# A change to a kernel

A Trainium2 kernel in Tile. Each change is traced through the code before it is run; then its result is given, and at the end why.

## The inputs

From the reference program:

~~~python
D_MODEL = 1024
BATCH = 1
SEQ = 512
DEPTH = 1
N_META = 16
D_FF = 2816
RET_HEADS = 4
RET_DK = 256
RET_DV = 512
RET_CHUNK = 128
ATT_HEADS = 8
ATT_DH = 128
IDX_HEADS = 8
IDX_DH = 64
TOPK_MAX = 256
DSA_QBLOCK = 32
ROPE_THETA = 10000.0
EPS = 1e-6
RET_QK = RET_HEADS * RET_DK
RET_V = RET_HEADS * RET_DV
ATT_W = ATT_HEADS * ATT_DH
IDX_Q = IDX_HEADS * IDX_DH
IN_SPLITS = (RET_QK, RET_QK, RET_V, RET_V, ATT_W, ATT_W, ATT_W, IDX_Q, IDX_DH, IDX_HEADS, D_MODEL, D_MODEL)
D_IN = sum(IN_SPLITS)
kernel_name = 'hybrid_retention_dsa_macaron'
_drawn_inputs = setup_inputs
def setup_inputs(seed: int = 0) -> dict:
    key = jax.random.key(seed)
    ks = jax.random.split(key, 16)
    f32 = jnp.float32
    def dense(k, fan_in, fan_out):
        return jax.random.normal(k, (DEPTH, fan_in, fan_out), f32) * fan_in ** -0.5
    def gain(k, shape):
        return 1.0 + 0.02 * jax.random.normal(k, shape, f32)
    return {
        'x': jax.random.normal(ks[0], (BATCH, SEQ, D_MODEL), f32),
        'meta_tokens': jax.random.normal(ks[1], (N_META, D_MODEL), f32),
        'ffn1_norm': gain(ks[2], (DEPTH, D_MODEL)),
        'ffn1_w_gate': dense(ks[3], D_MODEL, D_FF),
        'ffn1_w_up': dense(ks[4], D_MODEL, D_FF),
        'ffn1_w_down': dense(ks[5], D_FF, D_MODEL),
        'mix_norm': gain(ks[6], (DEPTH, D_MODEL)),
        'w_in': dense(ks[7], D_MODEL, D_IN),
        'w_ret_out': dense(ks[8], RET_V, D_MODEL),
        'w_att_out': dense(ks[9], ATT_W, D_MODEL),
        'w_mix_out': dense(ks[10], D_MODEL, D_MODEL),
        'ffn2_norm': gain(ks[11], (DEPTH, D_MODEL)),
        'ffn2_w_gate': dense(ks[12], D_MODEL, D_FF),
        'ffn2_w_up': dense(ks[13], D_MODEL, D_FF),
        'ffn2_w_down': dense(ks[14], D_FF, D_MODEL),
        'final_norm': gain(ks[15], (D_MODEL,)),
    }
def setup_inputs(seed=0):
    import zlib
    import numpy as np
    out = dict(_drawn_inputs(seed))
    spreads = {}
    factors = {'ffn1_norm': 5.001, 'mix_norm': 3.563, 'ffn2_norm': 7.467, 'final_norm': 2.86}
    for name, (base, spread) in spreads.items():
        noise = np.random.default_rng([zlib.crc32(name.encode()), seed]).standard_normal(out[name].shape)
        drawn = base * np.exp(spread * noise) if base else spread * noise
        out[name] = __import__('jax').numpy.asarray(drawn.astype(out[name].dtype))
    for name, factor in factors.items():
        out[name] = (out[name] * factor).astype(out[name].dtype)
    return out
~~~

## The kernel

This version passes the check below. Parts that the changes do not touch are left out, as marked.

~~~python
import math
from contextlib import ExitStack
import numpy as np
import concourse.bass as bass
import concourse.tile as tile
from concourse import mybir
from concourse.masks import make_identity
from concourse._compat import with_exitstack
F32 = mybir.dt.float32
F32R = mybir.dt.float32r
AF = mybir.ActivationFunctionType
ALU = mybir.AluOpType
PSUM = bass.MemoryType.PSUM
DRAM = bass.MemoryType.DRAM
P = 128
D = 1024
KD = D // P
S = 512
NM = 16
T = S + NM
TX = 576
WPAD = 64
# ... lines 23 to 26 left out
RH = 4
DK = 256
DV = 512
# ... lines 30 to 34 left out
EPS = 1e-6
NEG = -1.0e30
MARK = -3.0e38
OFF_RQ, OFF_RK, OFF_RV, OFF_RG = 0, 1024, 2048, 4096
OFF_AQ, OFF_AK, OFF_AV = 6144, 7168, 8192
OFF_IQ, OFF_IK, OFF_GR, OFF_GA = 9216, 9728, 9800, 10824
# ... lines 41 to 43 left out
def _constants():
    pos = np.arange(T, dtype=np.float32)
    rope = np.zeros((3, 2, P, T), np.float32)
    for i, d in enumerate((64, 128, 256)):
# ... lines 48 to 51 left out
        cos = np.tile(np.cos(ang), (reps, 1))
        sin = np.tile(np.sin(ang), (reps, 1))
        if d < 256:
            sign = np.where((np.arange(P) % d) < d // 2, -1.0, 1.0)
            sin = sin * sign[:, None]
# ... lines 57 to 68 left out
def kernel_body(ctx: ExitStack, tc: tile.TileContext, x, meta, g1, wg1, wu1, wd1, gm,
# ... lines 70 to 73 left out
    wg1, wu1, wd1, w_in = wg1[0], wu1[0], wd1[0], w_in[0]
    w_ro, w_ao, w_mo = w_ro[0], w_ao[0], w_mo[0]
    wg2, wu2, wd2 = wg2[0], wu2[0], wd2[0]
    ctx.enter_context(tc.manual_schedule(engines={mybir.EngineType.PE}))
    def pool(name, bufs=1, space=None, side=None):
# ... lines 79 to 82 left out
    cpool = ctx.enter_context(tc.tile_pool(name="cpool", bufs=1))
    xpool = ctx.enter_context(tc.tile_pool(name="xpool", bufs=1))
    wpool = ctx.enter_context(tc.tile_pool(name="wpool", bufs=2))
    dpool = ctx.enter_context(tc.tile_pool(name="dpool", bufs=1, space=DRAM))
    ident = cpool.tile([P, P], F32, name="ident")
    make_identity(nc, ident)
    ones = cpool.tile([P, 1], F32, name="ones")
    nc.gpsimd.memset(ones, 1.0)
    ones_r = cpool.tile([P, P], F32R, name="ones_r")
    nc.gpsimd.memset(ones_r.bitcast(F32), 1.0)
    mhalf = cpool.tile([P, 5], F32, name="mhalf")
    nc.gpsimd.memset(mhalf, -0.5)
    gains = cpool.tile([P, 3, KD], F32, name="gains")
    def split(src, hi, lo, eng=nc.vector):
# ... lines 97 to 104 left out
        raw = wpool.tile([P, 2048], F32, tag="raw", name="raw", bufs=2)
# ... lines 106 to 108 left out
    def split_w(v, eng=nc.vector):
        nk, n = v.shape[1], v.shape[2]
        hi = wpool.tile([P, 1024 + WPAD], F32R, tag="whi", name="whi", bufs=3)[:, w_at[0] :]
        lo = wpool.tile([P, 1024 + WPAD], F32R, tag="wlo", name="wlo", bufs=3)[:, w_at[0] :]
# ... lines 113 to 116 left out
    def mm3(outs, w, xs, nk, first=True, last=True, onto=False, between=()):
        wh, wl = w
        for k in range(nk):
            for at, do in between:
                if at == k:
                    do()
            xh, xl = xs(k)
            for i, (a, b) in enumerate(((wh, xh), (wh, xl), (wl, xh))):
                for o, sl in outs:
                    nc.tensor.matmul(o, a[:, k, :], b[:, sl], start=first and k == 0 and i == 0,
                                     stop=last and k == nk - 1 and i == 2, skip_group_check=onto)
# ... lines 128 to 133 left out
        def next(self):
            i = self.at
            self.at += 1
            j = i % self.step
            if j == 0:
                n = min(self.step, self.n - i) * P
                c = self.c0 + i * P
                self.raw = load_w(self.src[: self.nk * P, c : c + n], self.nk, n)
            return split_w(self.raw[:, :, j * P : (j + 1) * P])
    xs_now = {}
    def new_x(k, at=0):
        h = xpool.tile([P, TX], F32R, tag=f"xh{k}", name=f"xh{k}")[:, at : at + T]
        l = xpool.tile([P, TX], F32R, tag=f"xl{k}", name=f"xl{k}")[:, at : at + T]
        xs_now[k] = (h, l)
        return h, l
    def xs(k):
        return xs_now[k]
    REAL = slice(NM, T)
    LATE = slice(NM + P, T)
    NL = S - P
    def halves(t, cut=TH):
        a, b = t[:, 512 - cut : 512], t[:, 512 : 512 + T - cut]
        return [(a, slice(0, cut)), (b, slice(cut, T))], t[:, 512 - cut : 512 - cut + T]
    tp = {}
    def tmp():
# ... lines 159 to 172 stand in the diff
        r = sp.tile([P, 5], F32, tag="rcol", name="rcol", bufs=2)
        nc.gpsimd.tensor_tensor(r[:, :nb], ms[:, :nb], mhalf[:, :nb], ALU.pow)
        yield True
        yield True
        diag, hi, lo = (tmp() for _ in range(3))
        hi, lo = hi.bitcast(F32R), lo.bitcast(F32R)
        nc.vector.tensor_tensor(diag[:, :S].rearrange("p (b c) -> p b c", b=4),
                                ident.unsqueeze(1).to_broadcast([P, 4, P]),
                                r[:, :4].unsqueeze(2).to_broadcast([P, 4, P]), ALU.mult)
        if n > S:
            nc.vector.tensor_scalar(diag[:, S:n], ident[:, tail : tail + n - S], r[:, 4:5], None, ALU.mult)
        split(diag[:, :n], hi[:, :n], lo[:, :n])
        ps = psum()
        for c0 in range(0, n, S):
# ... lines 187 to 194 stand in the diff
        return -(-n // 64) * 64
    def add_square(h, ssum, first, tpool, n=T, bufs=2, eng=nc.gpsimd):
        if first:
            nc.scalar.activation(ssum[:, :n], h, AF.Square)
        else:
            sq = tpool.tile([P, wide(n)], F32, tag="sq", name="sq", bufs=bufs)
            nc.scalar.activation(sq[:, :n], h, AF.Square)
            eng.tensor_tensor(ssum[:, :n], ssum[:, :n], sq[:, :n], ALU.add)
    R = cpool.tile([P, T], F32, name="R", tag="R", bufs=2)
    R2 = cpool.tile([P, T], F32, name="R2", tag="R", bufs=2)
    ssum2 = cpool.tile([P, T], F32, name="ssum2", tag="ssum2")
    hd = dpool.tile([KD, P, S], F32, name="hd")
    vst = dpool.tile([6, P, 4, 4, P], F32, name="vst")
# ... lines 208 to 217 left out
    def in_two(src, hi, lo):
        nc.scalar.activation(hi, src, AF.Copy)
        return lambda: nc.vector.tensor_tensor(lo, src, hi.bitcast(F32), ALU.subtract)
    BUSY = {mybir.EngineType.PE, mybir.EngineType.Activation, mybir.EngineType.DVE}
    def steps_through(steps):
# ... lines 223 to 226 left out
        def upper(i):
            if i < len(steps):
# ... lines 229 to 231 left out
                hi, lo = (wpool.tile([P, 1024 + WPAD], F32R, tag=t, name=t, bufs=3)[:, at : at + n * c]
# ... lines 233 to 251 left out
    class Sevens:
# ... lines 253 to 256 left out
        def wsum(self):
            return self.sums.tile([P, 4 * self.n], F32, tag="wsum", name="wsum", bufs=2)
# ... lines 259 to 305 left out
        def moving(self, name):
# ... lines 307 to 309 left out
            k0, sl = {"B11": (0, self.one), "B21": (4, self.one), "B22": (4, self.two)}[name]
# ... lines 311 to 366 left out
        def pair_steps(self, f, soon):
            d, th = {}, self.th
            def take_gate(i, ps, other):
                if i == 0:
                    d["g"], d["st"] = self.room("g"), self.room("st")
                g, st = d["g"], d["st"]
# ... lines 373 to 380 left out
            def take_up(i, ps, other):
                if i == 0:
                    d["u"] = self.room("g")
                u, st = d["u"], d["st"]
                tiles = u.rearrange("p (a b) t -> p a (b t)", a=2)
# ... lines 386 to 402 left out
    def sm_tile(name):
        return mx["sm"].tile([P, S], F32, tag="sm", name=name)
    def mm_tile(name):
        return mx["mm"].tile([P, 1024], F32, tag="mm", name=name)
# ... lines 407 to 409 left out
    if True:
# ... lines 411 to 437 left out
        half = (slice(0, D // 2), slice(D // 2, D))
# ... lines 439 to 449 left out
        first_raw = [wpool.tile([P, 2048], F32, tag="raw", name="raw", bufs=2)[:, : KD * P]
                     .rearrange("p (k c) -> p k c", k=KD) for _ in range(2)]
        lo, hi = slice(0, 4), slice(4, 8)
        for cs, ks in zip(half, (lo, hi)):
# ... lines 454 to 502 left out
        sums = fp.tile([P, 5], F32, tag="sums", name="sums")
        nc.gpsimd.memset(sums, 1.0)
        junk = st_pool.tile([P, D], F32, tag="junk", name="junk")
        with tc.manual_schedule(engines={mybir.EngineType.PE, mybir.EngineType.Activation, mybir.EngineType.DVE}):
# ... lines 507 to 584 left out
        one, two = s1.one, s1.two
# ... lines 586 to 592 left out
        with tc.manual_schedule(engines=BUSY):
# ... lines 594 to 666 left out
        steps = down(0, 4, keep_sums)
# ... lines 668 to 676 left out
        first, second = slice(0, 2 * P), slice(2 * P, 4 * P)
# ... lines 678 to 685 left out
            dv["norm"] = rstd_steps(ssum2, T, D, R2, fp, lambda: mm_tile("psn"))
# ... lines 687 to 693 left out
        early = [(OFF_IQ + i * P, LATE) for i in range(4)] + [(OFF_IK, REAL)]
# ... lines 695 to 736 left out
                    outs, ps = halves(mm_tile("psrk"))
# ... lines 738 to 784 left out
        ret_k, ret_q = [], []
# ... lines 786 to 795 left out
        def rope_ops(at, cols):
            a, b = (p[0].bitcast(F32) for p in at)
            cs, sn = (t[:, cols] for t in tables)
# ... lines 799 to 816 left out
        class Values:
# ... lines 818 to 827 left out
            def sums(self, n, j):
# ... lines 829 to 867 left out
            def steps(self, nxt, beside):
# ... lines 869 to 923 left out
                ps = sm_tile("psgate")
# ... lines 925 to 937 left out
        with tc.manual_schedule(engines=BUSY):
# ... lines 939 to 965 left out
            for _ in range(3):
# ... lines 967 to 969 left out
            for _ in range(n_busy - 8):
                next(pipe)
            wss.close()
            sqp.append(sqs.enter_context(pool("sq", 1, side="right")))
            for _ in range(n_dense - n_busy - 4):
                next(pipe)
    w_at[0] = 0
    def rope_tables(i, mp):
        c = mp.tile([P, T], F32, tag="cos", name="cos", bufs=1)
        s = mp.tile([P, T], F32, tag="sin", name="sin", bufs=1)
# ... lines 980 to 986 stand in the diff
            lo, hi = slice(r, r + half), slice(r + half, r + 2 * half)
# ... lines 988 to 994 stand in the diff
        psw = sm_tile("psw")
        for j in range(1, 4):
            nc.tensor.transpose(psw[:, j * IH : (j + 1) * IH], iw[:, j * P : (j + 1) * P], ident[:IH, :IH])
        nc.scalar.activation(wt[:, 1:4, :], psw[:, IH : 4 * IH].rearrange("p (j h) -> p j h", h=IH),
                             AF.Copy, scale=float(np.float32(ID**-0.5) * np.float32(IH**-0.5)))
        for j in (3, 2, 1):
            n = P * (j + 1)
            for h0 in range(0, IH, 2):
                qh, ql = iqh[:, h0 // 2, :], iql[:, h0 // 2, :]
                qs = slice((j - 1) * P, j * P)
                pair = [sm_tile("pssc") for _ in range(2)]
                for i, (a, b) in enumerate(((qh, ikh), (qh, ikl), (ql, ikh))):
                    for ps, r in zip(pair, (0, 64)):
                        nc.tensor.matmul(ps[:, :n], a[r : r + 64, qs], b[r : r + 64, :n], start=i == 0, stop=i == 2)
                rels = [tmp() for _ in pair]
                for rel, ps in zip(rels, pair):
                    nc.scalar.activation(rel[:, :n], ps[:, :n], AF.Relu)
                for h, rel in enumerate(rels, h0):
                    nc.vector.scalar_tensor_tensor(
                        score[j], rel[:, :n], wt[:, j, h : h + 1],
                        caus[:, S - n :] if h == 0 else score[j], ALU.mult, ALU.add)
                yield
    def select_steps():
        for j in range(4):
            nc.gpsimd.memset(bias[j][:, :NM], 0.0)
        nc.gpsimd.tensor_copy(bias[0][:, NM:], caus[:, S - P :])
        for j in (3, 2, 1):
            for _ in range(TOPK // 8):
                top = bp.tile([P, 8], F32, tag="top", name="top", bufs=2)
                nc.vector.max(top, score[j])
                nc.vector.match_replace(score[j], top, score[j], MARK)
                yield
            nc.vector.tensor_scalar(bias[j][:, NM:], score[j], -2.0e38, NEG, ALU.is_gt, ALU.mult)
# ... lines 1028 to 1039 left out
        for r, part in ((0, 0), (32, 0), (64, 1)):
# ... lines 1041 to 1044 left out
        at = [32 * i for i in range(1, 3) if order[i] == "h"][0]
        nc.scalar.activation(t[at : at + NM], src, AF.Copy)
        at = 32 * order.index("l")
# ... lines 1048 to 1050 left out
    vr = {}
    def gate(cols, gp, tag="gate", wide=False):
        w = cols.next()
        ps = mm_tile("psgate")[:, :S] if wide else sm_tile("psgate")
        mm3([(ps, REAL)], w, xs, KD)
        t = gp.tile([P, S], F32, tag=tag, name="gate", bufs=2)
        nc.scalar.activation(t, ps, AF.Sigmoid)
        return t
    def gate_acc(c, t):
        nc.gpsimd.tensor_tensor(acc_r[c], acc_r[c], t, ALU.mult)
    def fetch_values(i, raw):
        nc.sync.dma_start(raw, vst[i].rearrange("p c b d -> p (c b d)"))
        return raw.rearrange("p (c t) -> p c t", c=4)
    def vraw():
        return vr["pool"].tile([P, 2048], F32, tag="vraw", name="vraw")
    if True:
# ... lines 1067 to 1082 stand in the diff
            nc.gpsimd.dma_start(iw, fs[64 : 64 + IH, 0, :])
            place_tails(0)
            nc.sync.dma_start(caus, causal)
            for i, t in enumerate((cos, sin)):
                nc.sync.dma_start(t, rope[2, i])
        def index_queries(i):
            late = slice(P, S)
            a, b = ia[:, :, :NL], ib[:, :, :NL]
            if i < 2:
                t, tb = ((a, cosi), (b, sini))[i]
                TT(t, t, tb[:, late].unsqueeze(1).to_broadcast([P, 4, NL]), ALU.mult)
            elif i == 2:
                TT(a, a, b, ALU.add)
                nc.scalar.activation(iqh, a, AF.Copy)
            else:
                TT(iql, a, iqh.bitcast(F32), ALU.subtract)
        def index_keys(i):
            a, b = ka[:64, :S], kb_[:64, :S]
            if i == 0:
                TT(a, a, cosi[:64], ALU.mult)
                TT(b, b, sini[:64], ALU.mult)
            elif i == 1:
                TT(a, a, b, ALU.add)
                for r in (0, 64):
                    nc.scalar.activation(ikh[r : r + 64], a, AF.Copy)
            else:
                for r in (0, 64):
                    TT(ikl[r : r + 64], a, ikh[r : r + 64].bitcast(F32), ALU.subtract)
        def new_decay(h):
            u = heads[h]["u"] = rt.tile([P, UW], F32, tag="u", name="u")
            nc.sync.dma_start(u, decay[h])
        def values_in(h):
            if not vr.get("parts"):
                vr["parts"] = [rt.tile([P, 4, S], F32R, tag=f"vo{i}", name="vo") for i in range(2)]
            parts, raw = vr["parts"], heads[h]["raw"]
            if h == 0:
                lows = [in_two(raw[c], *(p[:, c, :] for p in parts)) for c in range(4)]
            else:
                lows = [in_two(raw[:, c : c + 2], *(p[:, c : c + 2, :] for p in parts)) for c in (0, 2)]
            heads[h]["vs"] = [(parts[0][:, c, :], parts[1][:, c, :], tp["v"][:TR, c * P : (c + 1) * P]) for c in range(4)]
# ... lines 1123 to 1144 stand in the diff
            pss = []
            for kb in range(5):
                kn = P if kb < 4 else NM
                n = S - KQ[kb]
                ps = sm_tile("psst")
                ks = slice(kb * P, kb * P + kn)
                for k in range(2):
                    for i, (a, b) in enumerate(((rk[k][0], rq[k][0]), (rk[k][0], rq[k][1]), (rk[k][1], rq[k][0]))):
                        nc.tensor.matmul(ps[:kn, :n], a[:, ks], b[:, KQ[kb] :],
                                         start=k == 0 and i == 0, stop=k == 1 and i == 2)
                t = tmp()
                u0 = UB + NM + KQ[kb] - kb * P
                TT(t[:kn, :n], ps[:kn, :n], u[:kn, u0 : u0 + n], ALU.mult)
                low()
                if kb < 4:
                    ph = rt.tile([P, wide(n)], F32R, tag=f"ph{kb}", name="ph")[:, :n]
                    pl = rt.tile([P, wide(n)], F32R, tag=f"pl{kb}", name="pl")[:, :n]
                    low = in_two(t[:, :n], ph, pl)
                    prob.append((ph, pl))
                else:
                    split_rows(t[:NM, :NM], tp["p"][:, :NM], "hlh")
            heads[h]["prob"] = prob
        def weighted(ps, vb, prob):
            for kb in range(4):
                vh, vl = (part[:, kb * P : (kb + 1) * P] for part in vb[:2])
                ph, pl = prob[kb]
                for i, (a, b) in enumerate(((vh, ph), (vh, pl), (vl, ph))):
                    nc.tensor.matmul(ps[:, KQ[kb] :], a, b, start=kb == 0 and i == 0, stop=False)
            nc.tensor.matmul(ps[:, KQ[4] :], vb[2], tp["p"][:TR, :NM], start=False, stop=True)
        def weigh(h, c):
            d = heads[h]
            ps = sm_tile("pspv")
            weighted(ps, d["vs"][c], d["prob"])
            if c == 0:
                d["ssum"] = rt.tile([P, S], F32, tag="ossum", name="ossum")
            t = rt.tile([P, S], F32, tag="to", name="to", bufs=4)
            TT(t, ps, d["sg"][c], ALU.mult)
# ... lines 1182 to 1205 stand in the diff
                def pre():
                    if i % 2 == 0:
                        m = min(2, n - i) * width
                        raws[key, i] = load_w(src[: nk * P, c0 + i * width : c0 + i * width + m], nk, m)
                return pre, lambda: raws[key, i // 2 * 2][:, :, i % 2 * width : (i % 2 + 1) * width]
            return [one(i) for i in range(n)]
        picks = {}
        def pick(n):
            for _ in range(n):
                next(picks["steps"], None)
        def pair():
            next(picks["pairs"], None)
        def proj(name, sl, between, behind):
            def run(w, lower):
                if sl is None:
                    outs, ps = halves(mm_tile(name))
                else:
                    ps = sm_tile(name)
                    outs = [(ps, sl)]
                mm3(outs, w, xs, KD, between=between)
                lower()
                behind(ps)
            return run
        def steps_of(tiles_, runs):
# ... lines 1230 to 1273 stand in the diff
                    bring_index()
                    run0(w, lower)
                runs[0] = first
# ... lines 1277 to 1316 stand in the diff
                    if h == 0 and i == 0:
                        ixs.close()
                        ap = accs.enter_context(pool("acc", 1, side="right"))
                        acc_r.extend(ap.tile([P, S], F32, tag=f"accr{c}", name=f"accr{c}") for c in range(KD))
                        vr["pool"] = vrs.enter_context(pool("vraw", 1, side="right"))
                    if i == 0:
                        if h + 1 < RH:
                            new_decay(h + 1)
                            place_tails(h + 1)
                        n = (h + 1, 4)[h + 1 == RH]
                        raw = fetch_values(n, vraw())
                        if h + 1 < RH:
# ... lines 1329 to 1344 stand in the diff
                        else:
# ... lines 1346 to 1388 stand in the diff
            for _ in range(4):
                next(pipe)
        dense.close()
        later.close()
        tp["make"] = None
        sel = ExitStack()
        bp = sel.enter_context(pool("bp", 1, side="right"))
# ... lines 1396 to 1403 left out
        cosi, sini = (ix.tile([P, S], F32, tag=t, name=t) for t in ("cos", "sin"))
# ... lines 1405 to 1408 left out
        cos, sin = (rtab.tile([P, T], F32, tag=t, name=t) for t in ("cos", "sin"))
# ... lines 1410 to 1412 left out
        rt = rts.enter_context(pool("rt"))
        tp.update(pool=rt, bufs=4)
        gap(rt, 16)
        tails(rt, 64)
        ia, ib = (rt.tile([P, 4, S], F32, tag=f"vo{i}", name="ixs") for i in range(2))
        ka, kb_ = tmp(), tmp()
        with tc.manual_schedule(engines=BUSY):
            for _ in pipe:
                pass
            for _ in picks["steps"]:
                pass
        raw = vr["raw"]
        first_k, first_q, first_gate = first_kq
# ... lines 1426 to 1432 stand in the diff
    rtabs.close()
    f1s.close()
    gr = Cols(w_in, OFF_GR + 5 * P, KD - 5, step=1)
    ga = Cols(w_in, OFF_GA, KD, step=1)
    def gate_a(ps):
        mm3([(ps, REAL)], ga.next(), xs, KD)
        t = tp["pool"].tile([P, S], F32, tag="gate", name="gate", bufs=2)
        nc.scalar.activation(t, ps, AF.Sigmoid)
        return t
    with pool("ao") as ao:
        vo = [ao.tile([P, AH, S], F32R, tag=f"vo{i}", name="vo") for i in range(2)]
        ao_parts = [(vo[0][:, c, :], vo[1][:, c, :]) for c in range(AH)]
        with pool("at") as at:
            tp.update(pool=at, bufs=7)
            cos, sin = rope_tables(1, at)
            gap(at, 32)
            prob = []
            for j in range(4):
                wj = min(P * (j + 2), T)
# ... lines 1452 to 1454 left out
                prob.append(pj)
            tails(at, 48)
            cq, ck = (Cols(w_in, o_ + P, AH - 1, step=1) for o_ in (OFF_AQ, OFF_AK))
            scale = DH**-0.5
            def proj_q():
                w = cq.next()
# ... lines 1461 to 1468 stand in the diff
            def proj_k():
                w = ck.next()
# ... lines 1471 to 1478 stand in the diff
            def scores(q, k):
                for j in (2, 1, 0, 3):
                    n = NM + P * (j + 1)
                    qs = slice(j * P, (j + 1) * P)
                    if j < 3:
                        ps = sm_tile("psS")
                        outs = [(ps[:, : max(n, 256)], slice(0, max(n, 256)))]
                        sv = ps[:, :n]
                    else:
                        outs, sv = halves(mm_tile("psS3"))
                    for i, (a, b) in enumerate(((q[0], k[0]), (q[0], k[1]), (q[1], k[0]))):
                        for o_, sl in outs:
                            nc.tensor.matmul(o_, a[:, qs], b[:, sl], start=i == 0, stop=i == 2)
                    s = tmp()
# ... lines 1493 to 1500 left out
            def transpose_p():
                parts = []
                for kb in range(4):
# ... lines 1504 to 1508 left out
                    n = S - KQ[kb]
                    ph = at.tile([P, wide(n)], F32R, tag=f"pth{kb}", name="pth")[:, :n]
                    pl = at.tile([P, wide(n)], F32R, tag=f"ptl{kb}", name="ptl")[:, :n]
                    split(ps[:, KQ[kb] :], ph, pl)
                    parts.append((ph, pl))
                split_rows(ps[:NM, P - NM : P], tp["p"][:, :NM], "hlh")
                return parts
            def weigh_v(h, parts, v):
                ps = mm_tile("psao")[:, :S]
                weighted(ps, v, parts)
                split(ps, *ao_parts[h])
            def wide_gate():
                if gr.at < gr.n:
                    gate_acc(KD - gr.n + gr.at, gate(gr, at, wide=True))
                else:
# ... lines 1524 to 1534 stand in the diff
                if h == 0:
                    vs = split_values(raw, [v[:, :4, :] for v in vo])
                    raw = fetch_values(5, vraw())
                if more:
                    q, k = proj_q(), proj_k()
                else:
                    wide_gate()
                    wide_gate()
                pt = transpose_p()
                wide_gate()
# ... lines 1545 to 1581 left out
    s2.sums = ctx.enter_context(pool("sums2", 1))
    with pool("om") as ou:
# ... lines 1584 to 1611 left out
        norm = rstd_steps(ssum3, S, D, R3, ou, lambda: sm_tile("psn"))
# ... lines 1613 to 1622 left out
        for _ in norm:
# ... lines 1624 to 1627 left out
    R = R3
    mixps.close()
    with pool("hid2") as hidp, pool("f2ps", 8, PSUM) as f2ps, ExitStack() as later:
# ... lines 1631 to 1633 left out
        one, two = s2.one, s2.two
# ... lines 1635 to 1639 left out
        with tc.manual_schedule(engines=BUSY):
            psus = [tile_of(w, "psu")]
            w = split_w(raw0[:, :, P:])
            st = [s2.gate_of(ps0[i], ts[:, i, :], R) for i in range(2)]
# ... lines 1644 to 1649 left out
            pss = [tile_of(w, "psg")]
# ... lines 1651 to 1659 left out
            st = [s2.gate_of(pss[0], ts[:, 0, :], R)]
# ... lines 1661 to 1675 left out
        def down(f0, nf, n, taken_by):
            d = {}
            steps = []
            for at in range(n):
                c, k0 = divmod(at * 2, nf)
                def pre(at=at, c=c, k0=k0):
                    if at % 2 == 0:
                        d["raw"] = wpool.tile([P, 2048], F32, tag="raw", name="raw", bufs=2).rearrange("p (k c) -> p k c", k=4)
# ... lines 1684 to 1705 left out
        def finish(b, c):
            p, sums, hg = fin["p"], fin["sums"], fin["hg"]
            cs = slice(c * 512, (c + 1) * 512)
# ... lines 1709 to 1714 left out
            ms = p.tile([P, 2], F32, tag="fms", name="fms", bufs=4)
# ... lines 1716 to 1725 left out
        steps = down(0, 4, 4, keep)[0]
# ... lines 1727 to 1736 left out
        with tc.manual_schedule(engines=BUSY):
# ... lines 1738 to 1763 left out
        fin["sums"] = fp.tile([P, 4, 16], F32, tag="sums", name="sums")
        fin["hg"] = [fp.tile([P, D], F32, tag=f"hg{b}", name=f"hg{b}") for b in range(4)]
        for _ in pipe:
            pass
        f0 = groups[-1]
        raw = load_w(wd2[(f0 + 2) * P : (f0 + 6) * P, S:], 4, 512)
# ... lines 1770 to 1785 left out
def kernel(**inputs):
# ... lines 1787 to 1792 left out
    for name, a in given.items():
        arrays[f"in_{name}_dram"] = a
        args.append(nc.dram_tensor(f"in_{name}_dram", a.shape, mybir.dt.from_np(a.dtype), kind="ExternalInput").ap())
    for i, (shape, dtype) in enumerate(_OUTS):
        dt = mybir.dt.from_np(np.dtype(dtype))
        args.append(nc.dram_tensor(f"out_{i}_dram", shape, dt, kind="ExternalOutput").ap())
# ... lines 1799 to 1802 left out
~~~

## The check

Each version is built for the chip and then run in the instruction-level simulator with its race detector on. The run must end, and the outputs must be finite and agree with the reference within bounds. A version can fail by a data race, a semaphore race, a deadlock, NaN or inf, wrong values, a read of memory that it has not written, or a refusal by the build. The simulator fills memory that was never written with NaN and refuses most reads of bytes that still belong to an earlier tile. Tile gives a tile its slot at its first write; tiles of one tag take their slots in the order in which the code first writes them, while other ready work may be reordered; a deadlock over slots is found when the kernel is built. The race detector takes semaphore waits and drains, with what follows from them, as order. Queue order serves between TensorE's matmuls and transposes, except in the row-tile case below; on another engine it does not order a compute instruction's write after an earlier compute instruction's read, whatever the distance. It also counts as data races, when nothing orders them, two engines on one PSUM bank and 32-partition quadrant, reads included; two matmuls from different row tiles of one tiling mode into one bank and quadrant; and two Pool instructions in which different Q7 cores both read or both write the same 16 partitions, the cores being counted from each operand's start partition. A wait on an engine's compute instruction covers its earlier compute instructions. Most reads of SBUF or PSUM bytes last written under another tensor's name are refused, padding included.

## Change 1, to the kernel above

~~~diff
--- before.py
+++ after.py
@@ -159,14 +159,14 @@
         if tp.get("make"):
             return tp["make"]()
         return tp["pool"].tile([P, T], F32, tag="tmp", name="tmp", bufs=tp["bufs"])
-    def rstd_steps(ssum, n, dim, dst, sp, psum, late=False):
+    def rstd_steps(ssum, n, dim, dst, sp, psum):
         ends = [min(b * P, n - P) for b in range(-(-n // P))]
         nb = len(ends)
         col = psum()
         for b, t0 in enumerate(ends):
             nc.tensor.matmul(col[:, b : b + 1], ssum[:, t0 : t0 + P], ones, start=True, stop=True)
-        yield from rstd_of(col, n, dim, dst, sp, psum, P - (n - S), late)
-    def rstd_of(col, n, dim, dst, sp, psum, tail, late=False):
+        yield from rstd_of(col, n, dim, dst, sp, psum, P - (n - S))
+    def rstd_of(col, n, dim, dst, sp, psum, tail):
         nb = -(-n // P)
         ms = sp.tile([P, 5], F32, tag="ms", name="ms", bufs=2)
         nc.vector.tensor_scalar(ms[:, :nb], col[:, :nb], 1.0 / dim, EPS, ALU.mult, ALU.add)
@@ -187,8 +187,6 @@
             cs = slice(c0, min(c0 + S, n))
             for i, part in enumerate((hi, lo)):
                 nc.tensor.matmul(ps[:, cs], ones_r, part[:, cs], start=i == 0, stop=i == 1)
-        if late:
-            yield True
         nc.scalar.activation(dst, ps[:, :n], AF.Copy)
         yield False
     def wide(n):
@@ -980,7 +978,7 @@
         nc.scalar.dma_start(c, rope[i, 0])
         nc.scalar.dma_start(s, rope[i, 1])
         return c, s
-    def rope_swap(ps, cos, sin, half, n):
+    def rope_swap(ps, cos, sin, half, n, eng=nc.gpsimd):
         a, b = tmp(), tmp()
         av, bv = a[:, :n], b[:, :n]
         for r in range(0, P, 2 * half):
@@ -988,7 +986,7 @@
             nc.scalar.activation(bv[hi], ps[lo], AF.Copy)
             nc.scalar.activation(bv[lo], ps[hi], AF.Copy)
         nc.vector.tensor_tensor(av, ps, cos, ALU.mult)
-        nc.gpsimd.tensor_tensor(b[:, :n], b[:, :n], sin, ALU.mult)
+        eng.tensor_tensor(b[:, :n], b[:, :n], sin, ALU.mult)
         nc.vector.tensor_tensor(a[:, :n], a[:, :n], b[:, :n], ALU.add)
         return a[:, :n]
     def index_steps():
@@ -1067,16 +1065,16 @@
         TT = nc.vector.tensor_tensor
         heads = [dict(t=[], sg=[], o=[]) for _ in range(RH)]
         def bring_index():
+            new_decay(0)
+            heads[0]["raw"] = [rt.tile([P, S], F32, tag="to", name="vraw", bufs=4) for _ in range(4)]
+            for c in range(4):
+                nc.sync.dma_start(heads[0]["raw"][c], vst[0, :, c].rearrange("p b d -> p (b d)"))
             nc.sync.dma_start(ia[:, :, :NL], fq[:, :, :NL])
             for r in range(4):
                 o = r ^ 1
                 nc.gpsimd.dma_start(ib[32 * r : 32 * r + 32, :, :NL], fq[32 * o : 32 * o + 32, :, :NL])
             for i, t in enumerate((cosi, sini)):
                 nc.sync.dma_start(t, rope[0, i, :, REAL])
-            new_decay(0)
-            heads[0]["raw"] = [rt.tile([P, S], F32, tag="to", name="vraw", bufs=4) for _ in range(4)]
-            for c in range(4):
-                nc.sync.dma_start(heads[0]["raw"][c], vst[0, :, c].rearrange("p b d -> p (b d)"))
             nc.gpsimd.dma_start(ka[:64, :S], fs[:64, 0, :])
             for r in range(2):
                 nc.gpsimd.dma_start(kb_[32 * r : 32 * r + 32, :S], fs[32 * (1 - r) : 32 * (2 - r), 0, :])
@@ -1123,22 +1121,30 @@
             for low in lows:
                 low()
         def rope_pieces(pa, pb, cs, sn, n, at):
-            d = {}
-            def new(i):
-                d[i] = tmp()[:, :n]
-                return d[i]
-            def first():
-                TT(new(0), pa, cs, ALU.mult)
-                TT(new(1), pb, sn, ALU.mult)
-                TT(d[0], d[0], d[1], ALU.subtract)
-                d["low"] = in_two(d[0], *at[0])
-            def second():
-                TT(new(2), pb, cs, ALU.mult)
-                TT(new(3), pa, sn, ALU.mult)
-                d["low"]()
-                TT(d[2], d[2], d[3], ALU.add)
-                d["low"] = in_two(d[2], *at[1])
-            return first, second, lambda: d["low"]()
+            def new(a, b):
+                t = tmp()[:, :n]
+                TT(t, a, b, ALU.mult)
+                return t
+            a = new(pa, cs)
+            yield
+            b = new(pb, sn)
+            yield
+            TT(a, a, b, ALU.subtract)
+            low = in_two(a, *at[0])
+            yield
+            a = new(pb, cs)
+            yield
+            b = new(pa, sn)
+            yield
+            low()
+            TT(a, a, b, ALU.add)
+            low = in_two(a, *at[1])
+            yield
+            low()
+            yield
+        def some(steps_, n):
+            for _ in range(n):
+                next(steps_)
         def decayed(h):
             rq, rk, u = ret_q, ret_k, heads[h]["u"]
             prob, low = [], lambda: None
@@ -1182,24 +1188,42 @@
             add_square(ps, d["ssum"], c == 0, rt, S, 1, nc.vector)
             d["t"].append(t)
         def silu(h, ps):
-            sg = rt.tile([P, S], F32, tag="sg", name="sg", bufs=2)
+            sg = rt.tile([P, S], F32, tag="sg", name="sg", bufs=4)
             nc.scalar.activation(sg, ps, AF.Silu)
             heads[h]["sg"].append(sg)
-        def norm_start(h):
+        def norm_sums(h):
             d = heads[h]
+            col = sm_tile("psn")
+            for b in range(4):
+                nc.tensor.matmul(col[:, b : b + 1], d["ssum"][:, b * P : (b + 1) * P], ones, start=True, stop=True)
+            ms = rt.tile([P, 5], F32, tag="ms", name="ms", bufs=2)
+            nc.vector.tensor_scalar(ms[:, :4], col[:, :4], 1.0 / DV, EPS, ALU.mult, ALU.add)
+            r = d["rcol"] = rt.tile([P, 5], F32, tag="rcol", name="rcol", bufs=2)
+            nc.gpsimd.tensor_tensor(r[:, :4], ms[:, :4], mhalf[:, :4], ALU.pow)
+        def norm_diag(h):
+            d = heads[h]
+            diag = tmp()[:, :S]
+            d["diag"] = hi, lo = [tmp()[:, :S].bitcast(F32R) for _ in range(2)]
+            TT(diag.rearrange("p (b c) -> p b c", b=4), ident.unsqueeze(1).to_broadcast([P, 4, P]),
+               d["rcol"][:, :4].unsqueeze(2).to_broadcast([P, 4, P]), ALU.mult)
+            return in_two(diag, hi, lo)
+        def norm_all(h):
+            d = heads[h]
+            ps = sm_tile("psn")
+            for i, part in enumerate(d["diag"]):
+                nc.tensor.matmul(ps, ones_r, part, start=i == 0, stop=i == 1)
             d["rn"] = rt.tile([P, S], F32, tag="rn", name="rn")
-            d["norm"] = rstd_steps(d["ssum"], S, DV, d["rn"], rt, lambda: sm_tile("psn"), True)
-            next(d["norm"])
-            next(d["norm"])
-        def normed_parts(h):
-            d, low = heads[h], lambda: None
-            for c in range(4):
-                TT(d["t"][c], d["t"][c], d["rn"], ALU.mult)
+            nc.scalar.activation(d["rn"], ps, AF.Copy)
+        def normed_parts(h, c):
+            d = heads[h]
+            TT(d["t"][c], d["t"][c], d["rn"], ALU.mult)
+            o = tuple(p[:, c, :] for p in vr["parts"])
+            d["o"].append(o)
+            return in_two(d["t"][c], *o)
+        def two_normed_parts(h, c):
+            lows = [normed_parts(h, c + i) for i in range(2)]
+            for low in lows:
                 low()
-                o = tuple(p[:, c, :] for p in vr["parts"])
-                low = in_two(d["t"][c], *o)
-                d["o"].append(o)
-            low()
         raws = {}
         def tiles(key, src, c0, n, nk=KD, width=P):
             def one(i):
@@ -1230,44 +1254,51 @@
             return [(*t, r, 0) for t, r in zip(tiles_, runs)]
         THREE = ((2, pair), (4, pair), (7, pair))
         def gates_of(h):
+            p = h - 1
             def behind_0(ps):
                 silu(h, ps)
+                if h:
+                    low = norm_diag(p)
+                    if h > 1:
+                        pick(1)
+                    low()
+            def behind_1(ps):
+                silu(h, ps)
                 if h == 0:
+                    decayed(0)
                     index_queries(0)
+                else:
+                    two_normed_parts(p, 0)
+            def behind_2(ps):
+                silu(h, ps)
+                if h == 0:
                     index_queries(1)
+                    index_queries(2)
                 else:
-                    pick(1)
-            def behind_1(ps):
+                    two_normed_parts(p, 2)
+            def behind_3(ps):
+                silu(h, ps)
                 if h == 0:
-                    index_queries(2)
-                    silu(0, ps)
-                    decayed(0)
                     index_queries(3)
+                    values_in(0)
+                    picks["pairs"] = index_steps()
+                    picks["steps"] = select_steps()
+                elif h == 1:
+                    for _ in picks["pairs"]:
+                        pass
                 else:
-                    values_in(h)
-                    pick(1)
-                    silu(h, ps)
-                    weigh(h, 0)
-            def behind_2(ps):
-                if h == 0:
-                    values_in(0)
-                    weigh(0, 0)
-                    silu(0, ps)
-                    for i in range(3):
-                        index_keys(i)
-                else:
-                    pick(2)
-                    silu(h, ps)
-                    weigh(h, 1)
-            def behind_3(ps):
-                if h == 0:
-                    picks["pairs"] = index_steps()
-                    weigh(0, 1)
-                else:
-                    pick(2)
-                silu(h, ps)
-                weigh(h, 2)
-            runs = [proj("psrg", REAL, (), b) for b in (behind_0, behind_1, behind_2, behind_3)]
+                    if h == RH - 1:
+                        weigh(h, 0)
+                    pick(3)
+            sums, spread = (6, lambda: norm_sums(p)), (4, lambda: norm_all(p))
+            inside = [()] * 4
+            if h == 1:
+                inside = [((1, pair), (4, pair), sums), ((1, pair), spread, (6, pair)), ((1, pair), (4, pair), (6, pair)),
+                          ((1, pair), (3, pair), (6, pair))]
+            elif h:
+                some_picks = (3, lambda: pick(1))
+                inside = [(sums,), (spread,), (some_picks,), (some_picks,)]
+            runs = [proj("psrg", REAL, i, b) for i, b in zip(inside, (behind_0, behind_1, behind_2, behind_3))]
             if h == 0:
                 run0 = runs[0]
                 def first(w, lower):
@@ -1277,40 +1308,31 @@
             return steps_of(tiles(("rg", h), w_in, OFF_RG + h * DV, 4), runs)
         def queries_keys(h):
             pss, p = {}, h - 1
-            one = h == 1
-            ropes = {}
+            ropes = heads[h]["ropes"] = {}
             def q0(ps):
                 pss["qa"] = ps
-                if not one:
-                    pick(2)
-                weigh(p, 3)
+                if h == 1:
+                    index_keys(0)
+                    index_keys(1)
+                weigh(p, 0)
+                if h == 1:
+                    index_keys(2)
             def q1(ps):
                 pss["qb"] = ps
-                if not one:
-                    pick(3)
-                norm_start(p)
+                ropes["q"] = rope_pieces(pss["qa"], ps, cos[:, REAL], sin[:, REAL], S, ret_q)
+                some(ropes["q"], 5)
+                weigh(p, 1)
             def k0(ps):
                 pss["ka"] = ps
-                next(heads[p]["norm"])
-                ropes["q"] = rope_pieces(pss["qa"], pss["qb"], cos[:, REAL], sin[:, REAL], S, ret_q)
-                ropes["q"][0]()
-                ropes["q"][1]()
-                next(heads[p]["norm"])
+                some(ropes["q"], 1)
+                weigh(p, 2)
+                some(ropes["q"], 1)
             def k1(ps):
-                pss["kb"] = ps
-                ropes["q"][2]()
-                normed_parts(p)
-                ropes["k"] = rope_pieces(pss["ka"], pss["kb"], cos, sin, T, ret_k)
-                if one:
-                    for _ in picks["pairs"]:
-                        pass
-                    picks["steps"] = select_steps()
-            heads[h]["ropes"] = ropes
-            st = steps_of(tiles(("rq", h), w_in, OFF_RQ + h * DK, 2),
-                          [proj("psrq", REAL, THREE if one else (), q0), proj("psrq", REAL, THREE if one else (), q1)])
-            st += steps_of(tiles(("rk", h), w_in, OFF_RK + h * DK, 2),
-                           [proj("psrk", None, THREE if one else (), k0), proj("psrk", None, THREE if one else (), k1)])
-            return st
+                ropes["k"] = rope_pieces(pss["ka"], ps, cos, sin, T, ret_k)
+                weigh(p, 3)
+            inside = ((3, pair), (6, pair)) if h == 1 else ()
+            return (steps_of(tiles(("rq", h), w_in, OFF_RQ + h * DK, 2), [proj("psrq", REAL, (), q0), proj("psrq", REAL, (), q1)])
+                    + steps_of(tiles(("rk", h), w_in, OFF_RK + h * DK, 2), [proj("psrk", None, (), k0), proj("psrk", None, inside, k1)]))
         def outputs(h, beside):
             def step(i):
                 def run(w, lower):
@@ -1329,16 +1351,13 @@
                             heads[h + 1]["raw"] = raw
                         else:
                             vr["raw"] = raw
-                    pss = []
                     for j in range(2):
                         ps = sm_tile("psro")
                         mm3([(ps, slice(0, S))], [t[:, :, j * P : (j + 1) * P] for t in w],
                             lambda k: heads[h]["o"][k], DV // P)
-                        pss.append(ps)
                         if j == 0:
                             lower()
                             beside(i)
-                    for j, ps in enumerate(pss):
                         a = acc_r[2 * i + j]
                         if h == 0:
                             nc.scalar.activation(a, ps, AF.Copy)
@@ -1346,43 +1365,47 @@
                             TT(a, ps, a, ALU.add)
                     if i == 3 and h + 1 < RH:
                         decayed(h + 1)
+                        values_in(h + 1)
                 return run
             return steps_of(tiles(("ro", h), w_ro[h * DV : (h + 1) * DV, :], 0, 4, DV // P, 2 * P), [step(i) for i in range(4)])
         def beside_outputs(h):
             def beside(i):
                 if i < 3:
-                    heads[h + 1]["ropes"]["k"][i]()
-                else:
-                    pick(1)
+                    some(heads[h + 1]["ropes"]["k"], (3, 3, 1)[i])
+                pick(2 if h == 0 and i == 2 else 1)
             return beside
         last_gates, first_kq = [], []
         def keep_gate(ps):
-            t = rt.tile([P, S], F32, tag="sg", name="gate", bufs=2)
+            t = rt.tile([P, S], F32, tag="sg", name="gate", bufs=4)
             nc.scalar.activation(t, ps, AF.Sigmoid)
             last_gates.append(t)
+        p = RH - 1
         def last_0(ps):
-            pick(3)
-            weigh(RH - 1, 3)
             keep_gate(ps)
+            weigh(p, 1)
+            weigh(p, 2)
         def last_1(ps):
-            pick(3)
             keep_gate(ps)
-            norm_start(RH - 1)
+            weigh(p, 3)
+            pick(2)
         def last_2(ps):
             first_kq.append(ps)
-            next(heads[RH - 1]["norm"])
-            pick(2)
-            next(heads[RH - 1]["norm"])
+            low = norm_diag(p)
+            pick(1)
+            low()
         def last_3(ps):
             first_kq.append(ps)
-            normed_parts(RH - 1)
+            two_normed_parts(p, 0)
+            two_normed_parts(p, 2)
         more = gates_of(0)
         for h in range(1, RH):
-            more += queries_keys(h) + outputs(h - 1, beside_outputs(h - 1)) + gates_of(h)
+            gates = gates_of(h)
+            n = 4 - (h == p)
+            more += queries_keys(h) + gates[:n] + outputs(h - 1, beside_outputs(h - 1)) + gates[n:]
         more += steps_of(tiles("gr", w_in, OFF_GR + 2 * P, 2), [proj("psgate", REAL, (), last_0), proj("psgate", REAL, (), last_1)])
-        more += steps_of(tiles("ak", w_in, OFF_AK, 1), [proj("psak", None, (), last_2)])
-        more += steps_of(tiles("aq", w_in, OFF_AQ, 1), [proj("psaq", REAL, (), last_3)])
-        more += outputs(RH - 1, lambda i: pick(2))
+        more += steps_of(tiles("ak", w_in, OFF_AK, 1), [proj("psak", None, ((4, lambda: norm_sums(p)),), last_2)])
+        more += steps_of(tiles("aq", w_in, OFF_AQ, 1), [proj("psaq", REAL, ((3, lambda: norm_all(p)),), last_3)])
+        more += outputs(p, lambda i: pick(2))
         more += steps_of(tiles("gr4", w_in, OFF_GR + 4 * P, 1), [proj("psgate", REAL, (), first_kq.append)])
         steps += more
         with tc.manual_schedule(engines=BUSY):
@@ -1426,7 +1449,7 @@
         for c, t in enumerate(last_gates):
             gate_acc(2 + c, t)
         for c in range(2):
-            t = rt.tile([P, S], F32, tag="sg", name="gate", bufs=2)
+            t = rt.tile([P, S], F32, tag="sg", name="gate", bufs=4)
             nc.scalar.dma_start(t, gd[c])
             gate_acc(c, t)
         rts.close()
@@ -1461,8 +1484,8 @@
                 ps = sm_tile("psaq")
                 mm3([(ps, REAL)], w, xs, KD)
                 return rope_q(ps)
-            def rope_q(ps):
-                y = rope_swap(ps, cos[:, REAL], sin[:, REAL], 64, S)
+            def rope_q(ps, eng=nc.gpsimd):
+                y = rope_swap(ps, cos[:, REAL], sin[:, REAL], 64, S, eng)
                 q = [at.tile([P, S], F32R, tag=f"aq{i}", name="aq") for i in range(2)]
                 split(y, q[0], q[1])
                 return q
@@ -1471,8 +1494,8 @@
                 parts, ps = halves(mm_tile("psak"))
                 mm3(parts, w, xs, KD)
                 return rope_k(ps)
-            def rope_k(ps):
-                y = rope_swap(ps, cos, sin, 64, T)
+            def rope_k(ps, eng=nc.gpsimd):
+                y = rope_swap(ps, cos, sin, 64, T, eng)
                 k = [at.tile([P, TX], F32R, tag=f"ak{i}", name="ak")[:, :T] for i in range(2)]
                 split(y, k[0], k[1])
                 return k
@@ -1524,11 +1547,16 @@
                     t = gate_a(mm_tile("psga")[:, :S])
                     nc.sync.dma_start(gd[KD + ga.at - 1], t)
             place_tails(4)
-            k, q = rope_k(first_k), rope_q(first_q)
-            t = at.tile([P, S], F32, tag="gate", name="gate", bufs=2)
-            nc.scalar.activation(t, first_gate, AF.Sigmoid)
-            gate_acc(4, t)
-            wide_gate()
+            with tc.manual_schedule(engines=BUSY):
+                w = gr.next()
+                k, q = rope_k(first_k, nc.vector), rope_q(first_q, nc.vector)
+                t, t5 = (at.tile([P, S], F32, tag="gate", name="gate", bufs=2) for _ in range(2))
+                nc.scalar.activation(t, first_gate, AF.Sigmoid)
+                gate_acc(4, t)
+                ps = mm_tile("psgate")[:, :S]
+                mm3([(ps, REAL)], w, xs, KD)
+                nc.scalar.activation(t5, ps, AF.Sigmoid)
+                gate_acc(5, t5)
             for h in range(AH):
                 more = h + 1 < AH
                 scores(q, k)
~~~

### Trace

1. Hunks in the diff's order.
- `rstd_steps`, `rstd_of`: the `late` argument and its extra yield go.
- `rope_swap`: the engine of the sin product becomes a parameter.
- `bring_index`: `new_decay(0)` and the four "to" loads move ahead of the index loads.
- `rope_pieces`: a generator with seven yields, tag "tmp"; `some` steps it.
- `silu`: tag "sg" grows from 2 to 4 buffers (+4096 bytes per partition). `norm_start` splits into `norm_sums`, `norm_diag` and `norm_all`; `normed_parts` works per column.
- `gates_of`, `queries_keys`, `outputs`, `beside_outputs`, `last_*`: the order of weighing, norms, picks and pairs changes. Outputs of h-1 now follow gates of h.
- `keep_gate` and the last "sg" loads get 4 buffers.
- `rope_q`, `rope_k` take an engine; the attention opening goes under BUSY, with acc 5's gate inline.

2. `late`: do visible callers still fit? `rstd_steps(ssum2, T, D, R2, fp, ...)` and `rstd_steps(ssum3, S, D, R3, ou, ...)` pass six arguments, so both bind. The only visible user of `True` was the removed `norm_start`.

3. `rope_pieces` yields: product, product, subtract, product, product, add, low, which is 7. For q: 5 in `q1`, then 1 and 1 in `k0`. For k: (3, 3, 1). Each sums to 7, so `next(steps_)` never raises StopIteration.

4. "tmp" has 4 slots. Can the lists of the manual engines jam?
- Head 0: `ka` and `kb_` hold 2 until `index_keys(2)` in `q0` of h=1. `decayed(0)` in `behind_1` keeps at most two `t` live, since `low()` of the previous kb follows the next `TT(t...)`. 2+2=4.
- `q1`, after five steps: old a (awaiting `low()`), new a, new b: 3. `ka`, `kb_` were released in `q0`.
- Gates of h=1: `norm_diag` holds diag, hi, lo: 3; `low()` frees diag. Projection 1 runs a pair at k=1 (2 rels) beside hi and lo: 4. `spread` at k=4 reads hi and lo, then the pair at k=6 needs 2.
- The k rope inside outputs peaks at 3, and hi/lo are gone by then.
No trip exceeds four.

5. Pairs: three j times four h0 gives 12 yields. Calls: 2 in `k1`, then 2, 2, 3, 3 inside the gates of h=1: 12. `ikh` and `ikl` are written in `q0`, before the first pair. `behind_3` of h=1 exhausts the generator, and `ixs.close()` in outputs(0) comes after those gates. The first `pick` is in `beside(0)` of outputs(0), after the scores are complete. Its `caus` read falls after `ixs.close()`; in the earlier order the first pick, at i=3 of outputs(0), also fell after that close.

6. `vo0`/`vo1`: `ia`, `ib` share these tags with the value parts.
- `behind_3` of head 0 runs `index_queries(3)`, the last read of `ia`, then `values_in(0)`, the first write of the parts. The slot passes in order.
- Later: `weigh(h, 0..3)` reads the parts; `two_normed_parts(h, 0)` and `(h, 2)` overwrite them after `weigh(h,3)`; outputs(h) reads them; `values_in(h+1)` writes only after the j loop of step 3. Cross-engine waits are generated from these tile accesses.

7. "to", "sg", "ossum", "u".
- Head 0 raw takes four "to" slots. `values_in(0)` finishes before `weigh(0,0)` in `q0`.
- Middle head 1: t tiles are made in `queries_keys(2)`, normed in gates(2), used up before `weigh(2,0)`.
- Head 3: its gates split 3+1, so `weigh(3,0)` follows outputs(2), where `decayed(3)` and `values_in(3)` run. Head 2's t were normed in gates 1 and 2 of h=3, and its ossum was summed in gate 0.
- "sg": four silus per head, read by the four weighs before the next head's first silu. At the end `weigh(3,0)` frees one before `keep_gate` in `last_0`, and two more go before `last_1`. The final loads need two beside two kept gates: 4.
- `new_decay(h+1)` follows `decayed(h)`. `place_tails(h+1)` follows `weigh(h,3)`.

8. Norm data: `norm_sums` at k=6 reads ssum after `weigh(p,3)` in `k1`. All of ms[:, :4] and rcol[:, :4] is written before `norm_diag` reads it. The diagonal fills 4 × 128 = 512 columns; in_two writes hi on ScalarE and lo on VectorE before `norm_all`. Head 3 runs sums in "psak" at k=4, diagonal in `last_2`, spread in "psaq" at k=3. In order, with `1.0 / DV` and EPS kept.

9. PSUM. Both "psrk" tiles stay live across the gates. Does any mm tile arrive between? "psrg", "psn", "psst", "pspv", "psro" are all sm tiles; the next mm tile is after the k rope is finished. For sm, gates of h=1 hold psrg plus two pssc, with psn evacuated at once: at most 4. The earlier queries had qa, psrq and two pssc, also 4. In `q1` qa, qb and pspv make 3. Two engines reading one pspv bank go through tile tracking, which the language serializes per bank.

10. "raw" has 2 buffers. For h=3 gate 3 reads the pair loaded at i=2, held across outputs(2). Loads come as G2, O0, O2. O2 needs a slot while G2 is held: it takes O0's, freed by the splits of output tiles 0 and 1, which need nothing loaded after O2. Would a strict rotation jam it? Slots come from a free pool, and `decayed(0)` already passed two held `ka`, `kb_` slots. The next load then waits for G2 or O2, both freed by earlier work. The pipe's lookahead is left out, but the dependency is acyclic whatever it is.

11. Attention opening: `gr.next()` makes gr.at 1; acc index 8-3+0=5 matches `gate_acc(5, t5)`, so the next `wide_gate` gets 6. Tags "gate" (2) hold t and t5. first_k is one mm tile and is read by `rope_k` before "psgate". `first_kq` gets psak, psaq, gr4 in that order, matching the unpack. VectorE multiplying SBUF b by sin is legal; the copies that fill b are tracked writers.

12. Space: "sg" adds 4096 bytes per partition; the rt total cannot be formed from the printed lines. Closures: `p = RH - 1` is not rebound in any printed line before the pipe ends.

13. Weighing: no printed line breaks order, slots or values. The riskiest new access is gate 3's read of the raw tile held across outputs(2); it closes with O0's release feeding O2. The remaining doubts are the unseen space sum and pipe depth. The forecast is a pass; failing that, a build refusal for space or a slot deadlock.

Verdict before the run: it passes the check (chance of passing: 80 in 100).

### Result

The version passed the check. It also gave the right result on a Trainium2 chip.

## Why change 1 passed

A near version deadlocked:

~~~text
DeadlockException: Deadlock detected!
Tile raw_6449 (needed by I-6450, InstDMACopy from kernel.py::107) is waiting for a slot of tag 'raw' (without tag= or offset=, a tile's tag is its name) of pool 'wpool' (bufs=2); all of that tag's slots are held by raw_6152, raw_6318.
Tile vo_6307 (needed by I-6309, InstActivation from kernel.py::217) is waiting for a slot of tag 'vo0' of pool 'rt' (bufs=1); all of that tag's slots are held by ixs_6146.
Tile u_7536 (needed by I-7537, InstDMACopy from kernel.py::1111) is waiting for a slot of tag 'u' (without tag= or offset=, a tile's tag is its name) of pool 'rt' (bufs=1); all of that tag's slots are held by u_6763.
[cut]
~~~

From that version to this one (the hunks that bear on the fault; 7 others are left out):

~~~diff
--- before.py
+++ after.py
@@ -1251,45 +1255,49 @@
         THREE = ((2, pair), (4, pair), (7, pair))
         def gates_of(h):
+            p = h - 1
             def behind_0(ps):
                 silu(h, ps)
-                if h > 1:
-                    pick(2)
+                if h:
+                    low = norm_diag(p)
+                    if h > 1:
+                        pick(1)
+                    low()
             def behind_1(ps):
+                silu(h, ps)
                 if h == 0:
-                    silu(0, ps)
                     decayed(0)
-                    values_in(0)
                     index_queries(0)
                 else:
-                    values_in(h)
-                    pick(3 if h > 1 else 1)
-                    silu(h, ps)
-                    weigh(h, 0)
+                    two_normed_parts(p, 0)
             def behind_2(ps):
+                silu(h, ps)
                 if h == 0:
-                    weigh(0, 0)
-                    silu(0, ps)
                     index_queries(1)
                     index_queries(2)
                 else:
-                    pick(2 if h > 1 else 1)
-                    silu(h, ps)
-                    weigh(h, 1)
+                    two_normed_parts(p, 2)
             def behind_3(ps):
+                silu(h, ps)
                 if h == 0:
-                    weigh(0, 1)
-                    silu(0, ps)
                     index_queries(3)
-                    index_keys(0)
-                    index_keys(1)
-                    weigh(0, 2)
-                    index_keys(2)
+                    values_in(0)
                     picks["pairs"] = index_steps()
                     picks["steps"] = select_steps()
+                elif h == 1:
+                    for _ in picks["pairs"]:
+                        pass
                 else:
-                    pick(2)
-                    silu(h, ps)
-                    weigh(h, 2)
-            runs = [proj("psrg", REAL, ((4, pair),) if h == 1 else (), b) for b in (behind_0, behind_1, behind_2, behind_3)]
+                    if h == RH - 1:
+                        weigh(h, 0)
+                    pick(3)
+            sums, spread = (6, lambda: norm_sums(p)), (4, lambda: norm_all(p))
+            inside = [()] * 4
+            if h == 1:
+                inside = [((1, pair), (4, pair), sums), ((1, pair), spread, (6, pair)), ((1, pair), (4, pair), (6, pair)),
+                          ((1, pair), (3, pair), (6, pair))]
+            elif h:
+                some_picks = (3, lambda: pick(1))
+                inside = [(sums,), (spread,), (some_picks,), (some_picks,)]
+            runs = [proj("psrg", REAL, i, b) for i, b in zip(inside, (behind_0, behind_1, behind_2, behind_3))]
             if h == 0:
                 run0 = runs[0]
~~~

The riskiest spot is the single slot of tag "vo0". `ia, ib = (rt.tile([P, 4, S], F32, tag=f"vo{i}", name="ixs") ...)` and the value parts of `values_in` share it and the one slot of "vo1". The engines run in written order under `manual_schedule(engines=BUSY)`, so the parts must be first written after the last read of `ia`. In this version `behind_3` of head 0 has `index_queries(3)`, whose `TT(iql, a, ...)` is that last read, and then `values_in(0)`.

The near version called `values_in(0)` in `behind_1`, directly before `index_queries(0)`, with steps 1 to 3 later still. Its copies into the parts waited for `ia` to be released, while the reads of `ia` stood behind them: VectorE's `lo` writes need the ScalarE copy first. The message names that pair: `vo_6307`, needed by I-6309, waits for 'vo0', "held by ixs_6146". The lines on 'raw' and 'u' are likely the standstill behind it; the message names the tiles that hold those slots, but not why they are kept.

The kernel before the change was protected too: `index_queries(3)` ended `behind_1` and `values_in(0)` opened `behind_2`. The rule comes from the code and the message: a slot changes hands only after its old tile's last access.

The trace in hindsight. Step 6 decided it: "`index_queries(3)`, the last read of `ia`, then `values_in(0)`", which is the order the near version lacked.

Step 4 is false in "`ka` and `kb_` hold 2 until `index_keys(2)`": `kb_` is last read in `index_keys(1)`, by `TT(a, a, b, ALU.add)`; only `ka` lasts to `index_keys(2)`. The count of four is unaffected.

Step 1 is loose in "Outputs of h-1 now follow gates of h": with `n = 4 - (h == p)` the fourth gate of h=3 comes after outputs(2), as step 7 says.

Step 13 named the "raw" tile held across outputs(2) as riskiest; the near run's message lists a wait for 'raw' too, but the printed lines close a cycle only at 'vo0'.

Steps 10, 12 and 13 left the pipe's lookahead, the space sum and later rebinding of `p` to unseen lines; the pass settles that none of them breaks this version. The counts of 7 rope steps and 12 pairs hold on recounting.

To carry over. When steps under a manual schedule are reordered, list the tiles that share a one-slot tag under different names, and check that the new tile's first write stands after the old tile's last read in the written order.
